# A change to a kernel

A Trainium2 kernel in Tile. Each change is traced through the code before it is run; then its result is given, and at the end why.

## The inputs

From the reference program:

~~~python
D_MODEL = 1024
BATCH = 1
SEQ = 1024
DEPTH = 2
QBLOCK = 128
WINDOW = 128
EPS = 1e-6
ROPE_THETA = 10000.0
MLA_HEADS = D_MODEL // 128
MLA_Q_RANK = D_MODEL // 4
MLA_KV_RANK = D_MODEL // 8
MLA_NOPE = 64
MLA_ROPE = 32
MLA_V = 64
SWA_HEADS = D_MODEL // 128
SWA_KV_HEADS = SWA_HEADS // 4
SWA_HEAD_DIM = 64
FOX_HEADS = D_MODEL // 64
FOX_HEAD_DIM = 64
FOX_WIDTH = FOX_HEADS * FOX_HEAD_DIM
FORGET_BIAS_INIT = 2.0
EVEN_WIDTH = MLA_HEADS * MLA_V + SWA_HEADS * SWA_HEAD_DIM
EVEN_SPLITS = (MLA_Q_RANK, MLA_KV_RANK, MLA_ROPE, SWA_HEADS * SWA_HEAD_DIM,
               SWA_KV_HEADS * SWA_HEAD_DIM, SWA_KV_HEADS * SWA_HEAD_DIM, EVEN_WIDTH)
ODD_SPLITS = (FOX_WIDTH, FOX_WIDTH, FOX_WIDTH, FOX_HEADS, FOX_WIDTH)
N_EVEN = (DEPTH + 1) // 2
N_ODD = DEPTH // 2
kernel_name = "hybrid_mla_swa_fox_gated"
_drawn_inputs = setup_inputs
def setup_inputs(seed: int = 0) -> dict:
    key = jax.random.key(seed)
    ks = jax.random.split(key, 16)
    f32 = jnp.float32
    def w(k, shape, fan_in):
        return jax.random.normal(k, shape, f32) * (fan_in ** -0.5)
    def gain(k, shape):
        return 1.0 + 0.05 * jax.random.normal(k, shape, f32)
    x = jax.random.normal(ks[0], (BATCH, SEQ, D_MODEL), f32)
    positions = jnp.broadcast_to(jnp.arange(SEQ, dtype=jnp.int32), (BATCH, SEQ))
    return {
        "x": x,
        "positions": positions,
        "e_g_in": gain(ks[1], (N_EVEN, D_MODEL)),
        "e_w_in": w(ks[2], (N_EVEN, D_MODEL, sum(EVEN_SPLITS)), D_MODEL),
        "e_g_q_a": gain(ks[3], (N_EVEN, MLA_Q_RANK)),
        "e_w_q_up": w(ks[4], (N_EVEN, MLA_Q_RANK, MLA_HEADS * (MLA_NOPE + MLA_ROPE)), MLA_Q_RANK),
        "e_g_kv_a": gain(ks[5], (N_EVEN, MLA_KV_RANK)),
        "e_w_kv_up": w(ks[6], (N_EVEN, MLA_KV_RANK, MLA_HEADS * (MLA_NOPE + MLA_V)), MLA_KV_RANK),
        "e_sinks": jax.random.normal(ks[7], (N_EVEN, SWA_HEADS), f32),
        "e_w_out": w(ks[8], (N_EVEN, EVEN_WIDTH, D_MODEL), EVEN_WIDTH),
        "o_g_in": gain(ks[9], (N_ODD, D_MODEL)),
        "o_w_in": w(ks[10], (N_ODD, D_MODEL, sum(ODD_SPLITS)), D_MODEL),
        "o_b_f": FORGET_BIAS_INIT + 0.5 * jax.random.normal(ks[11], (N_ODD, FOX_HEADS), f32),
        "o_w_out": w(ks[12], (N_ODD, FOX_WIDTH, D_MODEL), FOX_WIDTH),
        "g_final": gain(ks[13], (D_MODEL,)),
    }
def setup_inputs(seed=0):
    import zlib
    import numpy as np
    out = dict(_drawn_inputs(seed))
    spreads = {}
    factors = {'e_g_in': 3.949, 'e_g_q_a': 8.0, 'e_g_kv_a': 8.0, 'e_sinks': 64.0, 'o_g_in': 2.691}
    for name, (base, spread) in spreads.items():
        noise = np.random.default_rng([zlib.crc32(name.encode()), seed]).standard_normal(out[name].shape)
        drawn = base * np.exp(spread * noise) if base else spread * noise
        out[name] = __import__('jax').numpy.asarray(drawn.astype(out[name].dtype))
    for name, factor in factors.items():
        out[name] = (out[name] * factor).astype(out[name].dtype)
    return out
~~~

## The kernel

This version passes the check below. Parts that the changes do not touch are left out, as marked.

~~~python
# ... lines 1 to 4 stand in the diff
from concourse import mybir
from concourse._compat import with_exitstack
from concourse.masks import make_identity
F32 = mybir.dt.float32
F32R = mybir.dt.float32r
I32 = mybir.dt.int32
BF16 = mybir.dt.bfloat16
AF = mybir.ActivationFunctionType
ALU = mybir.AluOpType
P = 128
S = 1024
D = 1024
NB = S // P
KC = D // P
EPS = 1e-6
BIG = 3.0e38
TWO_PI_INV = 0.15915494309189535
MAGIC = 12582912.0
C1 = 6.28125
C2 = 0.0019350051879882812
C3 = 3.019915981956753e-07
# ... lines 26 to 38 stand in the diff
@with_exitstack
def trunk(ctx, tc, x, positions, e_g_in, e_w_in, e_g_q_a, e_w_q_up, e_g_kv_a, e_w_kv_up,
          e_sinks, e_w_out, o_g_in, o_w_in, o_b_f, o_w_out, g_final, out):
    nc = tc.nc
    x, out = x[0], out[0]
    w0, wq_up, wkv_up, wo0 = e_w_in[0], e_w_q_up[0], e_w_kv_up[0], e_w_out[0]
    w1, wo1 = o_w_in[0], o_w_out[0]
    EQ = nc.sync
    cp = ctx.enter_context(tc.tile_pool(name="cp", bufs=1))
    sb = ctx.enter_context(tc.tile_pool(name="sb", bufs=2))
    ps = ctx.enter_context(tc.tile_pool(name="ps", bufs=2, space=bass.MemoryType.PSUM))
    dr = ctx.enter_context(tc.tile_pool(name="dr", bufs=1, space=bass.MemoryType.DRAM))
    TAGS = {"hh": (2, 16384), "hl": (2, 16384),
            "wr": (4, 2048), "wh": (3, 2048), "wl": (3, 2048),
            "qh": (2, 4096), "ql": (2, 4096), "kh": (2, 4096), "kl": (2, 4096), "kx": (2, 4096),
            "r0": (4, 2048), "r1": (4, 4096),
            "ph": (3, 2048), "pl": (3, 2048), "v": (3, 4096), "ld": (2, 4096),
            "gt": (4, 2048), "og": (2, 2048), "ob": (2, 2048), "ge": (2, 2048),
            "sm": (32, 16), "bs": (2, 1024)}
    BANKS = {"pj": 2, "s": 2, "t": 3, "o": 1}
# ... lines 59 to 61 left out
        bufs, size = TAGS[tag]
# ... lines 63 to 68 left out
    def pst(tag, n=512):
        count[0] += 1
        t = ps.tile([P, 512], F32, tag=tag, name=f"{tag}{count[0]}", bufs=BANKS[tag])
        return t[:, :n]
    def split(hi, lo, src, gain=None):
# ... lines 74 to 76 left out
        else:
# ... lines 78 to 80 left out
            return a.ins, b.ins
# ... lines 82 to 84 left out
    def mm3(o, ah, al, bh, bl, first, last):
        nc.tensor.matmul(out=o, lhsT=ah, rhs=bh, start=first, stop=False)
        nc.tensor.matmul(out=o, lhsT=ah, rhs=bl, start=False, stop=False)
        nc.tensor.matmul(out=o, lhsT=al, rhs=bh, start=False, stop=last)
    def inv_rms(ssq, n, width):
        a, y, t = (sbt("sm", [n]) for _ in range(3))
# ... lines 91 to 97 left out
        for _ in range(3):
# ... lines 99 to 102 left out
    def square_sum(src, acc, vector=False):
# ... lines 104 to 108 left out
    def load_cols(dst, pieces, k0, kn):
        at = 0
        for w, a, b in pieces:
            nc.sync.dma_start(out=dst[:, :, at:at + b - a],
                              in_=w[k0 * P:(k0 + kn) * P, a:b].rearrange("(k p) c -> p k c", p=P))
            at += b - a
    def weights(pieces):
        parts = []
        for k0 in (0, 4):
            raw = sbt("wr", [4, P])
            load_cols(raw, pieces, k0, 4)
# ... lines 120 to 124 left out
    def token_weights(pieces, cuts, tags_h, tags_l):
        n = sum(b - a for _, a, b in pieces)
        parts = []
        for (k0, kn), th, tl in zip(cuts, tags_h, tags_l):
            wh, wl = sbt(th, [kn, n], F32R), sbt(tl, [kn, n], F32R)
            step = 512 // n
            for k in range(0, kn, step):
                m = min(step, kn - k)
                raw = sbt("wr", [m, n])
                load_cols(raw, pieces, k0 + k, m)
                split_sb(wh[:, k:k + m, :], wl[:, k:k + m, :], raw)
            parts += [(wh[:, k, :], wl[:, k, :]) for k in range(kn)]
        return parts, n
    def token_project(blk, hT, parts, acc):
        hh, hl = hT[blk // 4]
# ... lines 140 to 156 stand in the diff
    def norm_T(blocks, hT, gcol):
        hh, hl = hT
        made = []
        for k in range(KC):
            t = pst("t" if k % 2 else "s")
            for b in range(4):
                nc.tensor.transpose(out=t[:, b * P:(b + 1) * P], in_=blocks[b](k), identity=ident)
            made.append(split(hh[:, k, :], hl[:, k, :], t, gains[:, gcol + k:gcol + k + 1]))
        return made
    def new_hT():
        return (sbt("hh", [KC, 512], F32R), sbt("hl", [KC, 512], F32R))
    def gate_evac(gts, scratch=None):
        def evac(hf, acc):
            e = sbt("ge", [512])
            nc.scalar.activation(out=e, in_=acc, func=AF.Tanh, scale=0.5)
            if scratch is None:
                gts[hf] = sbt("gt", [512])
            to = gts[hf] if scratch is None else e
            nc.vector.scalar_tensor_tensor(out=to, in0=e, scalar=1.0, in1=acc, op0=ALU.add, op1=ALU.mult)
            if scratch is not None:
                nc.sync.dma_start(out=scratch[hf], in_=e)
        return evac
    A, B = slice(0, 64), slice(64, 128)
    def stack_q(qa, qb):
        def evac(hf, acc):
            c = slice(hf * 512, (hf + 1) * 512)
            for q, hi, lo in ((qa, A, B), (qb, B, A)):
                nc.scalar.copy(out=q[hi, c], in_=acc[hi])
                nc.vector.tensor_tensor(out=q[lo, c], in0=acc[hi], in1=q[hi, c].bitcast(F32),
                                        op=ALU.subtract)
        return evac
    def stack_k(ka, kb, kx):
        def evac(hf, acc):
            c = slice(hf * 512, (hf + 1) * 512)
            for k, own, other in ((ka, A, B), (kb, B, A)):
                nc.scalar.copy(out=k[own, c], in_=acc[own])
                nc.scalar.copy(out=k[other, c], in_=acc[own])
                nc.vector.tensor_tensor(out=kx[own, c], in0=acc[own], in1=k[own, c].bitcast(F32),
                                        op=ALU.subtract)
        return evac
    def stacked_logits(s, q, k, kx, d, qc, kc):
        own = B if d else A
        nc.tensor.matmul(out=s, lhsT=q[:, qc], rhs=k[:, kc], start=True, stop=False)
        nc.tensor.matmul(out=s, lhsT=q[own, qc], rhs=kx[own, kc], start=False, stop=True)
    def o_evac(O, odd, ot):
        tmp = sbt("ob", [512])
        mine, other = (B, A) if odd else (A, B)
        nc.scalar.copy(out=tmp[mine], in_=O[other])
        nc.vector.tensor_tensor(out=ot[mine], in0=O[mine], in1=tmp[mine], op=ALU.add)
    def gated_store(ot, gt, G, ogs, chunk):
        GS.tensor_tensor(out=ot, in0=ot, in1=gt, op=ALU.mult)
        if chunk < KC - 1:
# ... lines 209 to 213 left out
    def normalise(row, rc, scale=0.5, engine=nc.gpsimd):
        engine.tensor_scalar(out=row, in0=row, scalar1=rc, scalar2=scale, op0=ALU.mult, op1=ALU.mult)
    def load_v(vscr, h):
        raw = sbt("ge", [NB, 64])
        nc.sync.dma_start(out=raw, in_=vscr[:, h * 64:(h + 1) * 64].rearrange("(b p) d -> p b d", p=P))
        v = sbt("v", [NB, P], F32R)
        hi, lo = (B, A) if h % 2 else (A, B)
# ... lines 221 to 227 stand in the diff
            L = (i + 1) * P
            row = sbt("r1" if G else "r0", [512 * (G + 1)])
            mn = None
            for u in range((L + 511) // 512):
                c0 = u * 512
                n = min(512, L - c0)
                s = pst("s", n)
                kc = slice(c0, c0 + n)
                diag = i // 4 == u
                logits(s, slice(i * P, (i + 1) * P), kc)
                if bias is not None:
                    add = bias()[:, kc]
                    if diag:
                        last_b = bias()[:, i * P:(i + 1) * P]
                        ME.tensor_tensor(out=last_b, in0=last_b, in1=tri, op=ALU.add)
                elif diag:
                    add = zrow[:, 512 - n:512]
                else:
                    add = zrow[:, 0:1].broadcast_to([P, n])
                nm = sbt("sm", [1])
                nc.vector.tensor_tensor_reduce(out=row[:, kc], in0=s, in1=add, scale=-scale,
# ... lines 249 to 254 stand in the diff
            nc.vector.reciprocal(out=den, in_=den)
            normalise(row[:, 0:L], den, engine=NORM(G, i % 4))
            if bias is None:
                st["rows"].append(row)
            else:
# ... lines 260 to 268 stand in the diff
                nc.tensor.transpose(out=t[:, b * P:(b + 1) * P], in_=rows[b][:, j * P:(j + 1) * P],
                                    identity=ident)
# ... lines 271 to 282 stand in the diff
        mn, den, es = (sbt("sm", [4]) for _ in range(3))
        for b in range(4):
            i = 4 * G + b
            lo_k = max(0, i - 1) * P
            n = (i + 1) * P - lo_k
            s = pst("s", n)
            logits(s, slice(i * P, (i + 1) * P), slice(lo_k, lo_k + n))
            r = row[:, b, 256 - n:]
# ... lines 291 to 293 left out
            nc.scalar.activation(out=r, in_=r, func=AF.Exp, scale=-1.0, bias=mn[:, b:b + 1],
                                 accum_out=den[:, b:b + 1])
            if b < 3:
                yield
        nc.scalar.activation(out=es, in_=mn, func=AF.Exp, bias=sinks[:, h:h + 1])
        nc.vector.tensor_tensor(out=den, in0=den, in1=es, op=ALU.add)
        nc.vector.reciprocal(out=den, in_=den)
        for b in range(4):
# ... lines 302 to 309 stand in the diff
            at = 0
            for jj in group:
                j = 4 * G + jj
                if j < 0:
                    continue
                first = at
                if jj >= 0:
                    nc.tensor.transpose(out=t[:, at:at + P], in_=row[:, jj, P:256], identity=ident)
                    at += P
                if jj < 3:
                    nc.tensor.transpose(out=t[:, at:at + P], in_=row[:, jj + 1, 0:P], identity=ident)
                    at += P
# ... lines 322 to 406 stand in the diff
    xrows = []
    for blk in range(4):
        r = sbt("r1", [D])
        nc.sync.dma_start(out=r, in_=x[blk * P:(blk + 1) * P, :])
        xrows.append(r)
# ... lines 412 to 423 left out
    p_ps = pst("pj", 32)
# ... lines 425 to 428 left out
    r_ang, r_k, r_kh, r_kl, r_r = (sbt(t, [NB, 16]) for t in ("gt", "ph", "ph", "pl", "gt"))
# ... lines 430 to 450 left out
    if ZA == 0:
        za, _ = token_weights([(w0, 0, 256)], [(0, 4), (4, 4)], ["qh", "qh"], ["ql", "ql"])
    for blk in range(4, NB):
        r = sbt(("ld", "ld", "kx", "kx")[blk - 4], [D])
        nc.sync.dma_start(out=r, in_=x[blk * P:(blk + 1) * P, :])
        xrows.append(r)
# ... lines 457 to 463 left out
    nc.gpsimd.affine_select(out=tri, in_=tri, pattern=[[-1, P]], compare_op=ALU.is_ge,
                            fill=-1e30, base=0, channel_multiplier=1)
# ... lines 466 to 469 left out
    nc.gpsimd.affine_select(out=d8, in_=d8, pattern=[[-1, 256]], compare_op=ALU.is_ge,
                            fill=1e30, base=P, channel_multiplier=1)
    nc.gpsimd.affine_select(out=d8, in_=d8, pattern=[[1, 256]], compare_op=ALU.is_ge,
                            fill=1e30, base=-1, channel_multiplier=-1)
    nsinks = cp.tile([P, 8], F32, name="nsinks")
    g_ps = pst("pj", 32)
# ... lines 476 to 483 left out
    ogs0 = dr.tile([KC, P, S], F32, name="ogs0")
    ogs1 = dr.tile([KC, P, S], F32, name="ogs1")
# ... lines 486 to 488 left out
    hT = []
    made = []
    behind = []
    for hf in range(2):
        rows = xrows[4 * hf:4 * hf + 4]
        ssq = sbt("sm", [4])
        for b in range(4):
            with ExitStack() as order:
                if hf and SQ_AFTER is not None:
                    order.enter_context(tc.issue_after(made[0][SQ_AFTER][1 if SQV(b) else 0]))
                square_sum(rows[b], ssq[:, b:b + 1], SQV(b))
        y = inv_rms(ssq, 4, D)
        for b in range(4):
            e = SC[b]
            if e == "A":
                nc.scalar.activation(out=rows[b], in_=rows[b], func=AF.Copy, scale=y[:, b:b + 1])
            elif e == "P":
                normalise(rows[b], y[:, b:b + 1], 1.0)
            else:
                nc.vector.tensor_scalar(out=rows[b], in0=rows[b], scalar1=y[:, b:b + 1], scalar2=None,
                                        op0=ALU.mult)
        hT.append(new_hT())
        with tc.manual_schedule(engines={mybir.EngineType.PE}) if hf == 0 and MANUAL else ExitStack():
            made.append(norm_T([lambda k, r=r: r[:, k * P:(k + 1) * P] for r in rows], hT[hf], 0))
    if ZA == 1:
        za, _ = token_weights([(w0, 0, 256)], [(0, 4), (4, 4)], ["qh", "qh"], ["ql", "ql"])
    with tc.issue_after(made[1][7][1]):
        nc.vector.tensor_scalar(out=nsinks, in0=sinks, scalar1=-1.0, scalar2=None, op0=ALU.mult)
    zb, _ = token_weights([(w0, 256, 416), (w0, VS, VS + 128)], [(0, 3), (3, 3), (6, 2)],
                          ["kh", "kh", "kx"], ["kl", "kl", "kx"])
    kpe = sbt("gt", [NB, 32])
    cqs, ssq_q, ssq_kv = [], [], []
    for hf in range(2):
        cq, ssq = sbt("r1", [4, 256]), sbt("sm", [4])
        for b in range(4):
            acc = pst("pj", 256)
            token_project(hf * 4 + b, hT, za, acc)
            nc.vector.tensor_copy(out=cq[:, b, :], in_=acc)
            square_sum(cq[:, b, :], ssq[:, b:b + 1])
        cqs.append(cq)
        ssq_q.append(ssq)
    wq = []
    for g in range(2):
        for k in range(2):
# ... lines 533 to 535 left out
            whi, wlo = sbt("ph", [4, P], F32R), sbt("pl", [4, P], F32R)
            wq.append((whi, wlo))
            for odd in range(2):
# ... lines 539 to 541 left out
                for at, a, n in ((nope, 0, 64), (pe, 64, 32), (pe + 32, 80, 16), (pe + 48, 64, 16)):
                    split_sb(hi[:, :, at:at + n], lo[:, :, at:at + n], src[:, :, a:a + n])
# ... lines 544 to 551 left out
    cT = [(sbt("qh", [S], F32R), sbt("ql", [S], F32R)) for _ in range(2)]
    for hf in range(2):
# ... lines 554 to 557 left out
        for c in range(2):
            t = pst("t")
# ... lines 560 to 562 left out
            cols = slice(hf * 512, (hf + 1) * 512)
            split(cT[c][0][:, cols], cT[c][1][:, cols], t, gains[:, 16 + c:17 + c])
    ckv = sbt("r1", [NB, P])
    for hf in range(2):
        ssq = sbt("sm", [4])
        for b in range(4):
            blk = hf * 4 + b
            acc = pst("s", 288)
            token_project(blk, hT, zb, acc)
# ... lines 572 to 577 left out
        ssq_kv.append(ssq)
    cT.append((sbt("kx", [S], F32R), sbt("kx", [S], F32R)))
    for hf in range(2):
        y = inv_rms(ssq_kv[hf], 4, 128)
        t = pst("t")
# ... lines 583 to 587 left out
        cols = slice(hf * 512, (hf + 1) * 512)
        split(cT[2][0][:, cols], cT[2][1][:, cols], t, gains[:, 18:19])
    csE, csO = sbt("r1", [S]), sbt("r1", [S])
    for hf in range(2):
        cols = slice(hf * 512, (hf + 1) * 512)
        b4 = slice(4 * hf, 4 * hf + 4)
        for m, dst in enumerate((csE, csO)):
# ... lines 595 to 602 left out
            t = pst("s")
            for b in range(4):
                nc.tensor.transpose(out=t[:, b * P:(b + 1) * P], in_=cs[:, b, :], identity=ident)
            nc.vector.tensor_copy(out=dst[:, cols], in_=t)
    kE, kO = [(sbt("kh", [S], F32R), sbt("kl", [S], F32R)) for _ in range(2)]
    for hf in range(2):
# ... lines 609 to 613 left out
        for i, (u, v) in enumerate(((a, cos), (b, sin), (b, cos), (a, sin))):
# ... lines 615 to 619 left out
        t = pst("s")
        for b in range(4):
            nc.tensor.transpose(out=t[:, b * P:(b + 1) * P], in_=kp[:, b, :], identity=ident)
        cols = slice(hf * 512, (hf + 1) * 512)
        split(kE[0][B, cols], kE[1][B, cols], t[B])
        split(kO[0][A, cols], kO[1][A, cols], t[A])
    def up_q(h):
        for hf in range(2):
            cols = slice(hf * 512, (hf + 1) * 512)
            acc = pst("pj")
            for c in range(2):
                mm3(acc, *(w[:, h % 4, :] for w in wq[2 * (h // 4) + c]), cT[c][0][:, cols], cT[c][1][:, cols],
                    c == 0, c == 1)
            st = sbt("r0", [512])
            nc.vector.tensor_tensor(out=st, in0=acc, in1=(csO if h % 2 else csE)[:, cols], op=ALU.mult)
            nc.sync.dma_start(out=qts[h, :, cols], in_=st)
    def up_k(pr):
        for hf in range(2):
            cols = slice(hf * 512, (hf + 1) * 512)
            acc = pst("pj")
            mm3(acc, wkh[:, pr * P:(pr + 1) * P], wkl[:, pr * P:(pr + 1) * P],
                cT[2][0][:, cols], cT[2][1][:, cols], True, True)
            st = sbt("r0", [512])
            nc.scalar.copy(out=st, in_=acc)
            nc.sync.dma_start(out=kts[pr, :, cols], in_=st)
    def up_v(blk):
        tok = slice(blk * P, (blk + 1) * P)
        acc = pst("s")
        mm3(acc, cT[2][0][:, tok], cT[2][1][:, tok], wkh[:, 512:1024], wkl[:, 512:1024], True, True)
        st = sbt("ob", [512])
        nc.scalar.copy(out=st, in_=acc)
        nc.sync.dma_start(out=vscr0[tok], in_=st)
    for pr in range(4):
        up_q(2 * pr)
        up_q(2 * pr + 1)
        up_k(pr)
        if pr < 2:
            for blk in range(4 * pr, 4 * pr + 4):
                up_v(blk)
    QH, KH, QE, KE, YQ = 1, 1, (lambda h: V_), (lambda h: V_), False
    def mla_prep(h, st):
        raw = sbt("ld", [S])
        nc.sync.dma_start(out=raw, in_=qts[h])
        st["q"] = sbt("qh", [S], F32R), sbt("ql", [S], F32R)
        for hf in range(QH):
            cols = slice(hf * (S // QH), (hf + 1) * (S // QH))
            split_sb(st["q"][0][:, cols], st["q"][1][:, cols], raw[:, cols], QE(hf))
            if YQ:
                yield
        k = kO if h % 2 else kE
        raw = sbt("ld", [S])
        r = B if h % 2 else A
        nc.sync.dma_start(out=raw[r], in_=kts[h // 2, r, :])
        for hf in range(KH):
            cols = slice(hf * (S // KH), (hf + 1) * (S // KH))
            split_sb(k[0][r, cols], k[1][r, cols], raw[r, cols], KE(hf))
            if YQ:
                yield
# ... lines 678 to 685 stand in the diff
    def mla_unit(h, G):
        st, pr, u = heads[h], pairs[h // 2], {}
        def logits(s, qc, kc):
            mm3(s, st["q"][0][:, qc], st["q"][1][:, qc], st["k"][0][:, kc], st["k"][1][:, kc], True, True)
        def done(O):
            if h % 2 == 0:
                pr.setdefault("ot", {})[G] = sbt("og", [512])
            o_evac(O, h % 2, pr["ot"][G])
            if h % 2:
                fill.need(f"gate{h // 2}", ready=lambda: pr["gt"][G] is not None)
# ... lines 696 to 702 stand in the diff
        for hf in range(2):
            gts[hf] = sbt("gt", [512])
# ... lines 705 to 711 stand in the diff
            fill.add(f"gate{pr}", gate_chunk([(w0, GATE0 + pr * P, GATE0 + (pr + 1) * P)], hT,
                                             pairs[pr]["gt"]), [("pv", "mla", h - 3, 1)] * (pr > 1))
        elif h < 7:
            fill.add(f"early{h // 2}", gate_chunk(swa_gate(h // 2), hT, None, sgs[h // 2]))
        for G in range(2):
            units.append(mla_unit(h, G))
    swa = {}
    chunks = [{"gt": [None, None]} for _ in range(4)]
    def swa_k():
# ... lines 721 to 727 stand in the diff
                           hT, stack_q(*chunks[c]["q"]))
    def swa_bias(c, d):
        sbias = sbt("bs", [256])
        nc.gpsimd.tensor_scalar(out=sbias, in0=d8, scalar1=-(2.0 ** -(c + 4 * d + 1)), scalar2=1.0,
                                op0=ALU.mult, op1=ALU.mult)
        chunks[c]["bias", d] = sbias
        yield
    def swa_unit(c, d, G):
        st, u = chunks[c], {}
        def logits(s, qc, kc):
            stacked_logits(s, st["q"][d], swa["k"][d], swa["kx"], d, qc, kc)
        def done(O):
            if d == 0:
                st.setdefault("ot", {})[G] = sbt("og", [512])
            o_evac(O, d, st["ot"][G])
            if d:
                fill.need(f"gate{4 + c}", ready=lambda: st["gt"][G] is not None)
# ... lines 745 to 762 stand in the diff
            for e in range(KC):
                raw = sbt("wr", [512])
                for src, at in rows_of(e):
                    m = src.shape[0]
                    nc.sync.dma_start(out=raw[at:at + m], in_=src[:, nh * 512:(nh + 1) * 512])
                split_sb(wh[:, e, :], wl[:, e, :], raw, nc.vector if e % 2 else nc.gpsimd)
        yield
    def out_proj(nh, blk, ogs, ots, wo, resid, dst):
# ... lines 771 to 781 left out
            parts += [(oh[:, e, :], ol[:, e, :]) for e in range(4)]
        r = sbt("gt", [512])
        nc.sync.dma_start(out=r, in_=resid[tok, nh * 512:(nh + 1) * 512])
        acc = pst("pj")
# ... lines 786 to 792 stand in the diff
        if e < 4:
            return [(wo0[e * P:(e + 1) * P, :], 0)]
        c = e - 4
        return [(wo0[512 + 64 * c:576 + 64 * c, :], 0), (wo0[768 + 64 * c:832 + 64 * c, :], 64)]
    wo, hT_next = [], []
    xa = [[], []]
    ssqs = [[cp.tile([P, 4], F32, name=f"ss{nh}{hf}") for hf in range(2)] for nh in range(2)]
    def next_norm(hf):
# ... lines 801 to 804 left out
        for b in range(4):
# ... lines 806 to 808 left out
            parts.append(lambda k, pa=pa: pa[k // 4][:, (k % 4) * P:(k % 4 + 1) * P])
        hT_next.append(new_hT())
        norm_T(parts, hT_next[hf], 8)
    def out0(nh, blk):
        if nh:
            xa[1].append(sbt("r0", [512]))
        elif blk % 2 == 0:
            pair = sbt(("qh", "ql", "kh", "kl")[blk // 2], [2, 512])
            xa[0].extend([pair[:, 0, :], pair[:, 1, :]])
        dst = xa[nh][blk]
        yield from out_proj(nh, blk, ogs0, chunks[3]["ot"], wo, x, dst)
        square_sum(dst, ssqs[nh][blk // 4][:, blk % 4:blk % 4 + 1])
        nc.sync.dma_start(out=x1s[blk * P:(blk + 1) * P, nh * 512:(nh + 1) * 512], in_=dst)
# ... lines 822 to 832 stand in the diff
    def values(g, tags_h, tags_l):
        pieces = [(w1, FV + 256 * g, FV + 256 * (g + 1))]
        cuts = [(0, 4), (4, 4)]
        if g == 0:
            pieces.append((w1, FF, FF + 16))
            cuts = [(0, 3), (3, 3), (6, 2)]
        parts, n = token_weights(pieces, cuts, tags_h, tags_l)
        for blk in range(NB):
            acc = pst("pj", n)
            token_project(blk, hT, parts, acc)
            vst = sbt("ge", [256])
            nc.scalar.copy(out=vst, in_=acc[:, 0:256])
            nc.sync.dma_start(out=vscr1[blk * P:(blk + 1) * P, 256 * g:256 * (g + 1)], in_=vst)
            if g == 0:
                nc.vector.tensor_tensor(out=flog[:, blk, :], in0=acc[:, 256:272], in1=bf_b, op=ALU.add)
            yield
    for g in range(4):
# ... lines 850 to 853 left out
        for _ in values(g, *tags):
            pass
# ... lines 856 to 869 left out
    for hf in range(2):
        t = pst("t")
# ... lines 872 to 876 left out
                                 op0=ALU.mult, op1=ALU.add)
    nc.vector.tensor_scalar(out=lc[0:16], in0=lc[0:16], scalar1=-8.0, scalar2=None, op0=ALU.mult)
    nc.sync.dma_start(out=lcs, in_=lc[0:16])
    fox = [{"gt": [None, None]} for _ in range(8)]
# ... lines 881 to 890 stand in the diff
        st["bias", h % 2] = sbt("ld", [S])
        nc.sync.dma_start(out=st["bias", h % 2], in_=lcs[h].partition_broadcast(P))
        yield
    def fox_unit(pr, d, G):
        st, u = fox[pr], {}
        def logits(s, qc, kc):
            stacked_logits(s, st["q"][d], st["k"][d], st["kx"], d, qc, kc)
        def done(O):
            if d == 0:
                st.setdefault("ot", {})[G] = sbt("og", [512])
            o_evac(O, d, st["ot"][G])
            if d:
                fill.need(f"fgate{pr}", ready=lambda: st["gt"][G] is not None)
                gated_store(st["ot"][G], st["gt"][G], G, ogs1, pr)
        def rows():
            if G:
                nc.sync.dma_start(out=st["bias", d][:, 0:512], in_=lcs[2 * pr + d, 0:512].partition_broadcast(P))
# ... lines 908 to 918 stand in the diff
            add_load(0)
# ... lines 920 to 939 stand in the diff
        for nh in range(2):
            cols = slice(nh * 512, (nh + 1) * 512)
            yield from out_proj(nh, blk, ogs1, fox[7]["ot"], wo1_parts, x1s, y[:, cols])
            square_sum(y[:, cols], ss[nh])
            yield
        nc.vector.tensor_tensor(out=ss[0], in0=ss[0], in1=ss[1], op=ALU.add)
        r = inv_rms(ss[0], 1, D)
        nc.vector.scalar_tensor_tensor(out=y, in0=y, scalar=r, in1=gfin[0], op0=ALU.mult, op1=ALU.mult)
# ... lines 948 to 955 stand in the diff
def kernel(**inputs):
    import concourse.bacc as _bacc
    from concourse.bass_utils import run_bass_kernel_spmd as _run
    nc = _bacc.Bacc("TRN2", target_bir_lowering=False, num_devices=1)
    arrays, args = {}, []
    for name in _INS:
        a = np.ascontiguousarray(inputs[name])
        arrays[f"in_{name}"] = a
        args.append(nc.dram_tensor(f"in_{name}", a.shape, mybir.dt.from_np(a.dtype), kind="ExternalInput").ap())
    args.append(nc.dram_tensor("out_y", (1, S, D), F32, kind="ExternalOutput").ap())
# ... lines 966 to 969 left out
~~~

## The check

Each version is built for the chip and then run in the instruction-level simulator with its race detector on. The run must end, and the outputs must be finite and agree with the reference within bounds. A version can fail by a data race, a semaphore race, a deadlock, NaN or inf, wrong values, a read of memory that it has not written, or a refusal by the build. The simulator fills memory that was never written with NaN and refuses most reads of bytes that still belong to an earlier tile. Tile gives a tile its slot at its first write; tiles of one tag take their slots in the order in which the code first writes them, while other ready work may be reordered; a deadlock over slots is found when the kernel is built.

## Change 1, to the kernel above

~~~diff
--- before.py
+++ after.py
@@ -1,4 +1,5 @@
 from contextlib import ExitStack
+from functools import partial
 import numpy as np
 import concourse.bass as bass
 import concourse.tile as tile
@@ -26,13 +27,13 @@
 PI_SAFE = 3.1415925
 INV_FREQ = [float(np.float32(1.0) / np.float32(10000.0 ** (2 * j / 32.0))) for j in range(16)]
 SQ_AFTER, SQV, SC, MANUAL, LATER, ZA = None, (lambda b: False), "PVVV", False, None, 0
-MLA_RATE, SWA_RATE, FOX_RATE = 0.15, 0.39, 0.28
-W1, W2, W3 = 1.0, (1.0, 1.0, 1.0, 1.0), 1.0
-HG = {2: (1, 0, 0)}
-HQ, HK = {}, {}
-def HH(h, pr):
-    return {i: ("at", "fox", 2 * pr + d, G, s) for i, (d, G, s) in h.items() if 2 * pr + d >= 0} if 0 <= pr < 7 else {}
 MEN = "gpsimd"
+W_FOX = {(0, 8): "TLMFLFTLMFLFTLMFLFTLMFLFMFFFMF", (1, 4): "TLFFMTFMTLFFMTFMTLFFMTFMTLFFMTF",
+         (0, 4): "TLMFTLFMTLFMTLFMFF", (1, 8): "TLFLFMTFMTLFLFMTFMTLFLFMTFMTLFLFMTF", (1, 0): "TFMTFFMTFMTFFMTFMTFFMTFMTFF", (0, 0): "TMFTFMFTMFTM"}
+W_MLA = {(0, 8): "TLMLTLMLFTLMLTLMLFMF", (1, 4): "TLFMTMTLMTFMTLMTMTLMTF",
+         (0, 4): "TLMTLFMTLMTLFM"}
+W_SWA = {None: "TLLMFTLLMF"}
+MAN0, MAN1 = False, True
 TC_KW = dict(schedule_with_timeline_sim=True)
 CQ, CKV, KPE, QS, KS, VS, GATE0 = 0, 256, 384, 416, 928, 1056, 1184
 FQ, FK, FV, FF, FG = 0, 1024, 2048, 3072, 3088
@@ -140,17 +141,14 @@
         c = slice((blk % 4) * P, (blk % 4 + 1) * P)
         for k, (wh, wl) in enumerate(parts):
             mm3(acc, hh[:, k, c], hl[:, k, c], wh, wl, k == 0, k == len(parts) - 1)
-    def project(pieces, hT, evac, holds={}):
+    def project(pieces, hT, evac):
         parts = weights(pieces)
         for hf in range(2):
             hh, hl = hT[hf]
+            acc = pst("pj")
             for k in range(KC):
-                if k % 4 == 0 and 2 * hf + k // 4 in holds:
-                    yield holds[2 * hf + k // 4]
-                if k == 0:
-                    acc = pst("pj")
                 mm3(acc, *parts[k], hh[:, k, :], hl[:, k, :], k == 0, k == KC - 1)
-                if k == 3:
+                if k < KC - 1:
                     yield
             evac(hf, acc)
             yield
@@ -221,7 +219,6 @@
         nc.scalar.copy(out=v[:, :, hi], in_=raw)
         LV.tensor_tensor(out=v[:, :, lo], in0=raw, in1=v[:, :, hi].bitcast(F32), op=ALU.subtract)
         return v
-    marks, last = {}, [None]
     def causal_rows(st, G, logits, scale, bias):
         st["rows"] = []
         for i in range(4 * G, 4 * G + 4) if bias is None else range(4 * G + 3, 4 * G - 1, -1):
@@ -249,6 +246,8 @@
                                                scalar=BIG if mn is None else mn, op0=ALU.add,
                                                op1=ALU.min, accum_out=nm)
                 mn = nm
+                if c0 + n < L:
+                    yield
             den = sbt("sm", [1])
             nc.scalar.activation(out=row[:, 0:L], in_=row[:, 0:L], func=AF.Exp, scale=-1.0, bias=mn,
                                  accum_out=den)
@@ -260,9 +259,15 @@
                 st["rows"].insert(0, row)
             yield
     def causal_pv(st, G, v, done):
-        rows = st["rows"]
-        O = pst("o")
-        for j in range(4 * G + 4):
+        rows, n, O = st["rows"], 4 * G + 4, []
+        def products(j, cols, ph, pl):
+            if j == 0:
+                O.append(pst("o"))
+            nc.tensor.matmul(out=O[0][:, cols], lhsT=v()[:, j, :], rhs=ph[:, cols], start=j == 0, stop=False)
+            nc.tensor.matmul(out=O[0][:, cols], lhsT=v()[:, j, :], rhs=pl[:, cols], start=False, stop=j == n - 1)
+            if j == n - 1:
+                done(O[0])
+        for j in range(n):
             t = pst("t")
             b0 = max(0, j - 4 * G)
             for b in range(b0, 4):
@@ -271,12 +276,7 @@
             cols = slice(b0 * P, 512)
             ph, pl = sbt("ph", [512], F32R), sbt("pl", [512], F32R)
             split(ph[:, cols], pl[:, cols], t[:, cols])
-            nc.tensor.matmul(out=O[:, cols], lhsT=v()[:, j, :], rhs=ph[:, cols], start=j == 0, stop=False)
-            last[0] = (nc.tensor.matmul(out=O[:, cols], lhsT=v()[:, j, :], rhs=pl[:, cols], start=False,
-                                          stop=j == 4 * G + 3).ins)
-            if j == 4 * G + 3:
-                done(O)
-            yield
+            yield partial(products, j, cols, ph, pl)
     def swa_rows(st, G, h, logits, sbias):
         row = sbt("r1", [4, 256])
         st["row"] = row
@@ -302,8 +302,17 @@
             normalise(row[:, b, P if 4 * G + b == 0 else 0:], den[:, b:b + 1], engine=NSWA(b))
         yield
     def swa_pv(st, G, v, done):
-        row = st["row"]
-        O = pst("o")
+        row, O = st["row"], []
+        def products(group, spans, ph, pl):
+            if group[0] == 0:
+                O.append(pst("o"))
+            for j, q0, f, n in spans:
+                for rhs, first in ((ph, True), (pl, False)):
+                    nc.tensor.matmul(out=O[0][:, q0:q0 + n], lhsT=v()[:, j, :], rhs=rhs[:, f:f + n],
+                                     start=first and j == 4 * G, stop=not first and j == 4 * G + 3,
+                                     skip_group_check=True)
+            if group[0] < 0:
+                done(O[0])
         for group in ((0, 2), (-1, 1, 3)):
             t = pst("t")
             spans = []
@@ -322,85 +331,80 @@
                 spans.append((j, max(jj, 0) * P, first, at - first))
             ph, pl = sbt("ph", [512], F32R), sbt("pl", [512], F32R)
             split(ph[:, :at], pl[:, :at], t[:, :at])
-            for j, q0, f, n in spans:
-                nc.tensor.matmul(out=O[:, q0:q0 + n], lhsT=v()[:, j, :], rhs=ph[:, f:f + n],
-                                 start=j == 4 * G, stop=False, skip_group_check=True)
-                mark = nc.tensor.matmul(out=O[:, q0:q0 + n], lhsT=v()[:, j, :], rhs=pl[:, f:f + n],
-                                        start=False, stop=j == 4 * G + 3, skip_group_check=True)
-            last[0] = mark.ins
-            if group[0] < 0:
-                done(O)
-            yield
+            yield partial(products, group, spans, ph, pl)
     class Filler:
         def __init__(self):
-            self.items, self.credit, self.rate, self.done = [], 0.0, 0.0, set()
-            self.held = {}
+            self.work, self.loads, self.done = [], [], set()
         def add(self, name, gen, after=()):
-            self.items.append((name, gen, after))
+            self.work.append((name, gen, after))
+        def load(self, name, gen, after=()):
+            self.loads.append((name, gen, after))
+        def free(self, items):
+            return items and all(a in self.done for a in items[0][2])
+        def ahead(self):
+            while self.free(self.loads):
+                name, gen, _ = self.loads.pop(0)
+                for _ in gen:
+                    pass
+                self.done.add(name)
         def step(self):
-            for name, gen, after in list(self.items):
-                if name in self.held and self.held[name] not in self.done:
-                    continue
-                if any(a not in self.done for a in after):
-                    return False
+            self.ahead()
+            if self.free(self.work):
                 try:
-                    with ExitStack() as order:
-                        if name in self.held and self.held[name] in marks:
-                            order.enter_context(tc.issue_after(marks[self.held[name]]))
-                        told = next(gen)
-                    if told:
-                        self.held[name] = told
-                    return True
+                    next(self.work[0][1])
                 except StopIteration:
-                    self.done.add(name)
-                    self.items.remove((name, gen, after))
-            return False
-        def tick(self, weight=1.0):
-            self.credit += self.rate * weight
-            while self.credit >= 1.0:
-                self.credit -= 1.0
-                self.step()
+                    self.done.add(self.work.pop(0)[0])
+                    self.step()
         def need(self, *names, ready=None):
             for name in names:
                 while name not in self.done and not (ready and ready()):
-                    self.credit -= 1.0
-                    if name in self.held:
-                        self.done.add(self.held[name])
-                    if not self.step():
-                        assert name in self.done, (name, self.items[0])
-            self.credit = max(self.credit, -2.0)
+                    self.ahead()
+                    if name not in self.done:
+                        assert self.free(self.work), (name, self.work[0], self.loads[:1])
+                        self.step()
         def drain(self):
-            while self.items:
-                self.done.update(self.held.values())
-                assert self.step() or not self.items, self.items[0]
-            self.credit = 0.0
+            while self.work or self.loads:
+                self.ahead()
+                assert self.free(self.work) or not self.work, self.work[0]
+                self.step()
     fill = Filler()
-    FOX_ORDER = [(0, 1), (0, 0), (1, 1), (1, 0)], [(0, 0), (1, 0), (0, 1), (1, 1)]
     UNIT_ORDER = [(0, 0), (0, 1), (1, 0), (1, 1)], [(0, 0), (1, 0), (0, 1), (1, 1)]
     def run_units(units):
+        pending = []
         def start(u):
             fill.need(*u["need"])
-            return u["rows"]()
-        rows = start(units[0])
-        for _ in rows:
-            fill.tick()
-        fill.done.add(("rows",) + units[0]["key"])
+            yield from u["rows"]()
+            fill.done.add(("rows",) + u["key"])
+        def turned(u):
+            for k, products in enumerate(u["pv"]()):
+                pending.append((products, u["key"] if k == u["steps"] - 1 else None))
+                yield
+        def multiply():
+            products, last = pending.pop(0)
+            products()
+            if last:
+                fill.done.add(("pv",) + last)
+                fill.ahead()
+        for _ in start(units[0]):
+            pass
         for i, u in enumerate(units):
-            fill.rate = u.get("rate", fill.rate)
-            nxt = start(units[i + 1]) if i + 1 < len(units) else iter(())
-            n = u["steps"]
-            for s, _ in enumerate(u["pv"]()):
-                for _ in range((s + 1) * 4 // n - s * 4 // n):
-                    next(nxt, None)
-                    fill.tick(W3)
-                marks[("at",) + u["key"] + (s,)] = last[0]
-                fill.done.add(("at",) + u["key"] + (s,))
-                fill.tick(W1 if s < n - 4 else W2[s - n + 4])
-            for _ in nxt:
-                fill.tick()
-            fill.done.add(("pv",) + u["key"])
-            if i + 1 < len(units):
-                fill.done.add(("rows",) + units[i + 1]["key"])
+            pv = turned(u)
+            rows = start(units[i + 1]) if i + 1 < len(units) else iter(())
+            for c in u["window"](units[i + 1] if i + 1 < len(units) else None):
+                if c == "T":
+                    next(pv, None)
+                elif c == "M" and pending:
+                    multiply()
+                elif c == "L":
+                    next(rows, None)
+                elif c == "F":
+                    fill.step()
+            for left in (pv, rows):
+                for _ in left:
+                    pass
+            fill.ahead()
+        while pending:
+            multiply()
     nc.scalar.preload_act_table_set("trig_and_small")
     posi = sbt("bs", [P], I32)[0:NB]
     EQ.dma_start(out=posi, in_=positions.rearrange("o (k p) -> (o k) p", p=P))
@@ -678,8 +682,8 @@
         st["k"] = k
         st["v"] = load_v(vscr0, h)
         yield
-    def gate_chunk(pieces, hT, gts, scratch=None, holds={}):
-        return project(pieces, hT, gate_evac(gts, scratch), holds)
+    def gate_chunk(pieces, hT, gts, scratch=None):
+        return project(pieces, hT, gate_evac(gts, scratch))
     heads = [{} for _ in range(8)]
     units = []
     pairs = [{"gt": [None, None]} for _ in range(4)]
@@ -696,7 +700,8 @@
                 gated_store(pr["ot"][G], pr["gt"][G], G, ogs0, h // 2)
         return {"rows": lambda: causal_rows(u, G, logits, 96.0 ** -0.5, None),
                 "pv": lambda: causal_pv(u, G, lambda: st["v"], done),
-                "key": ("mla", h, G), "steps": 4 * G + 4, "need": [f"prep{h}"], "rate": MLA_RATE}
+                "key": ("mla", h, G), "steps": 4 * G + 4, "need": [f"prep{h}"],
+                "chunks": 4 * G + 4, "window": lambda nx: W_MLA[G, nx["chunks"]]}
     def swa_gate(c):
         return [(w0, GATE0 + 512 + 64 * c, GATE0 + 576 + 64 * c), (w0, GATE0 + 768 + 64 * c, GATE0 + 832 + 64 * c)]
     def early_gate(c, gts):
@@ -705,7 +710,7 @@
             nc.sync.dma_start(out=gts[hf], in_=sgs[c, hf])
         yield
     for h in range(8):
-        fill.add(f"prep{h}", mla_prep(h, heads[h]),
+        fill.load(f"prep{h}", mla_prep(h, heads[h]),
                  [("rows", "mla", h - 2, 1)] * (h > 1) + [("pv", "mla", h - 3, 1)] * (h > 2))
         if h % 2 == 0:
             pr = h // 2
@@ -721,7 +726,9 @@
         swa["k"] = sbt("kh", [S], F32R), sbt("kl", [S], F32R)
         swa["kx"] = sbt("kx", [S], F32R)
         yield from project([(w0, KS, KS + P)], hT, stack_k(*swa["k"], swa["kx"]))
+    def swa_v():
         swa["v"] = [load_v(vscrs, 0), load_v(vscrs, 1)]
+        yield
     def swa_q(c):
         chunks[c]["q"] = sbt("qh", [S], F32R), sbt("ql", [S], F32R)
         yield from project([(w0, QS + 64 * c, QS + 64 * c + 64), (w0, QS + 256 + 64 * c, QS + 320 + 64 * c)],
@@ -745,18 +752,19 @@
                 gated_store(st["ot"][G], st["gt"][G], G, ogs0, 4 + c)
         return {"rows": lambda: swa_rows(u, G, c + 4 * d, logits, lambda: st["bias", d]),
                 "pv": lambda: swa_pv(u, G, lambda: swa["v"][d], done),
-                "key": ("swa", 2 * c + d, G), "steps": 2, "need": ["ks", f"qs{c}", f"bias{c}{d}"], "rate": SWA_RATE}
+                "key": ("swa", 2 * c + d, G), "steps": 2, "need": ["ks", "vs", f"qs{c}", f"bias{c}{d}"],
+                "chunks": 4, "window": lambda nx: W_SWA[None]}
     fill.add("ks", swa_k(), [("rows", "mla", 7, 1)])
+    fill.load("vs", swa_v(), [("pv", "mla", 6, 1)])
     for c in range(4):
         fill.add(f"qs{c}", swa_q(c), [("rows", "swa", 2 * c - 3, 1)] * (c > 1))
         for d in range(2):
-            fill.add(f"bias{c}{d}", swa_bias(c, d), [("rows", "swa", 2 * c + d - 2, 1)] * (c > 0))
-        fill.add(f"gate{4 + c}", early_gate(c, chunks[c]["gt"]) if c < 3 else
-                 gate_chunk(swa_gate(c), hT, chunks[c]["gt"]),
-                 [("pv", "swa", 2 * c - 3, 1) if c > 1 else ("pv", "mla", 2 * c + 5, 1)])
+            fill.load(f"bias{c}{d}", swa_bias(c, d), [("rows", "swa", 2 * c + d - 2, 1)] * (c > 0))
+        add, what = ((fill.load, early_gate(c, chunks[c]["gt"])) if c < 3 else
+                     (fill.add, gate_chunk(swa_gate(c), hT, chunks[c]["gt"])))
+        add(f"gate{4 + c}", what, [("pv", "swa", 2 * c - 3, 1) if c > 1 else ("pv", "mla", 2 * c + 5, 1)])
         for d, G in UNIT_ORDER[c == 3]:
             units.append(swa_unit(c, d, G))
-    fill.rate = MLA_RATE
     def load_wo(rows_of, halves):
         halves += [new_hT() for _ in range(2)]
         for nh, (wh, wl) in enumerate(halves):
@@ -786,7 +794,7 @@
         wh, wl = wo[nh]
         for e in range(KC):
             mm3(acc, *parts[e], wh[:, e, :], wl[:, e, :], e == 0, e == KC - 1)
-            if e == 3:
+            if e < KC - 1:
                 yield
         nc.vector.tensor_tensor(out=dst, in0=acc, in1=r, op=ALU.add)
     def rows0(e):
@@ -822,11 +830,12 @@
         if nh == 1 and blk % 4 == 3:
             next_norm(blk // 4)
         yield
-    fill.add("wo0", load_wo(rows0, wo))
+    fill.load("wo0", load_wo(rows0, wo), ["qs3", "gate7"])
     for nh in range(2):
         for blk in range(NB):
-            fill.add(f"out0{nh}{blk}", out0(nh, blk), [("pv", "swa", 7, blk // 4)])
-    run_units(units)
+            fill.add(f"out0{nh}{blk}", out0(nh, blk), ["wo0", ("pv", "swa", 7, blk // 4)])
+    with tc.manual_schedule(engines={mybir.EngineType.PE}) if MAN0 else ExitStack():
+        run_units(units)
     fill.drain()
     hT = hT_next
     flog = sbt("gt", [NB, 16])
@@ -881,10 +890,10 @@
     def fox_qk(pr):
         st = fox[pr]
         st["q"] = sbt("qh", [S], F32R), sbt("ql", [S], F32R)
-        yield from project([(w1, FQ + pr * P, FQ + (pr + 1) * P)], hT, stack_q(*st["q"]), HH(HQ, pr - 1))
+        yield from project([(w1, FQ + pr * P, FQ + (pr + 1) * P)], hT, stack_q(*st["q"]))
         st["k"] = sbt("kh", [S], F32R), sbt("kl", [S], F32R)
         st["kx"] = sbt("kx", [S], F32R)
-        yield from project([(w1, FK + pr * P, FK + (pr + 1) * P)], hT, stack_k(*st["k"], st["kx"]), HH(HK, pr - 1))
+        yield from project([(w1, FK + pr * P, FK + (pr + 1) * P)], hT, stack_k(*st["k"], st["kx"]))
     def fox_load(h):
         st = fox[h // 2]
         st["v", h % 2] = load_v(vscr1, h)
@@ -908,11 +917,12 @@
             yield from causal_rows(u, G, logits, 0.125, lambda: st["bias", d])
         return {"rows": rows,
                 "pv": lambda: causal_pv(u, G, lambda: st["v", d], done),
-                "key": ("fox", 2 * pr + d, G), "steps": 4 * G + 4, "need": [f"qk{pr}", f"load{2 * pr + d}"], "rate": FOX_RATE}
+                "key": ("fox", 2 * pr + d, G), "steps": 4 * G + 4, "need": [f"qk{pr}", f"load{2 * pr + d}"],
+                "chunks": 4 * G + 4, "window": lambda nx: W_FOX[G, nx["chunks"] if nx else 0]}
     units = []
     for pr in range(8):
         def add_load(h):
-            fill.add(f"load{h}", fox_load(h),
+            fill.load(f"load{h}", fox_load(h),
                      [("rows", "fox", h - 2, 1)] * (h > 1) + [("pv", "fox", h - 3, 1)] * (h > 2))
         if pr == 0:
             fill.add("qk0", fox_qk(0))
@@ -920,20 +930,20 @@
         add_load(2 * pr + 1)
         if pr < 7:
             fill.add(f"qk{pr + 1}", fox_qk(pr + 1), [("rows", "fox", 2 * pr - 1, 1)] * (pr > 0))
-        fill.add(f"fgate{pr}", gate_chunk([(w1, FG + pr * P, FG + (pr + 1) * P)], hT, fox[pr]["gt"], None, HH(HG, pr)),
+        fill.add(f"fgate{pr}", gate_chunk([(w1, FG + pr * P, FG + (pr + 1) * P)], hT, fox[pr]["gt"]),
                  [("pv", "fox", 2 * pr - 3, 1)] * (pr > 1))
         if pr < 7:
             add_load(2 * pr + 2)
         for d, G in UNIT_ORDER[pr == 7]:
             units.append(fox_unit(pr, d, G))
     wo1_parts = []
-    fill.add("wo1", load_wo(lambda e: [(wo1[e * P:(e + 1) * P, :], 0)], wo1_parts))
+    fill.load("wo1", load_wo(lambda e: [(wo1[e * P:(e + 1) * P, :], 0)], wo1_parts), ["fgate7"])
     gfin = []
     def final_gain():
         gfin.append(sbt("kx", [D]))
         nc.sync.dma_start(out=gfin[0], in_=g_final.partition_broadcast(P))
         yield
-    fill.add("gfin", final_gain(), [("rows", "fox", 13, 1)])
+    fill.load("gfin", final_gain(), [("rows", "fox", 13, 1)])
     def out1(blk):
         y = sbt(("qh", "ql", "kh", "kl")[blk % 4], [D])
         ss = [sbt("sm", [1]) for _ in range(2)]
@@ -948,8 +958,9 @@
         nc.sync.dma_start(out=out[blk * P:(blk + 1) * P, :], in_=y)
         yield
     for blk in range(NB):
-        fill.add(f"out1{blk}", out1(blk), [("pv", "fox", 15, blk // 4)])
-    run_units(units)
+        fill.add(f"out1{blk}", out1(blk), ["wo1", "gfin", ("pv", "fox", 15, blk // 4)])
+    with tc.manual_schedule(engines={mybir.EngineType.PE}) if MAN1 else ExitStack():
+        run_units(units)
     fill.drain()
 _INS = ["x", "positions", "e_g_in", "e_w_in", "e_g_q_a", "e_w_q_up", "e_g_kv_a", "e_w_kv_up", "e_sinks",
         "e_w_out", "o_g_in", "o_w_in", "o_b_f", "o_w_out", "g_final"]
~~~

### Trace

1. The diff, hunk by hunk.
 - `partial` is imported. Rates are replaced by window strings, `MAN0=False`, `MAN1=True`.
 - `project`: `acc` (tag `pj`) is taken at k=0, and it yields after every k<7.
 - `causal_rows`: one more yield per 512 columns.
 - `causal_pv`, `swa_pv`: yield deferred `products`. `O` (tag `o`, one bank) is taken inside the first product. Tags `t` (3), `ph` and `pl` (3 each).
 - `Filler`: splits into `work` and `loads`. `run_units` follows the strings.
 - `swa_v`: separated from `swa_k`. Preps, biases, early gates, `wo0`, `wo1` and `gfin` become loads.
 - `out_proj`: yields after each e<7.
 - Both `run_units` calls are wrapped; only the FoX one gets `manual_schedule` on PE.

2. Can the deferred `O` mix two units? `pending` is FIFO. Product j=0 of the next unit comes after j=n-1 of the previous one, which calls `done(O[0])` and so the evacuation. The next matmul takes the `o` bank after those reads. Each unit has its own `O` list, and `partial` binds j, cols, ph, pl by value. The start flag stays on j=0, whose cols are 0:512 because b0=0, and stop stays on the last j. This closes.

3. SWA products: group (0,2) comes first. j=4G starts with the span at q0=0, and its `start` clears the bank's bits. The Trainium skill's PSUM page says later writes without the flag overwrite where the bit is clear and add where it is set, so columns first touched by j=2 or j=-1 remain right. Group (-1,1,3) calls `done`. The order matches the old loop.

4. Do `ph`/`pl` run out? FoX (1,4) has 8 T and 7 M, leaving 1 pending. (0,8) has 4 T and 6 M, so 1+4-6 ends at 0, the spare M being skipped by `and pending`. At most 2 are pending after a T, against 3 slots. Closed by the count.

5. Are rows finished before their transposes? After the string, `for left in (pv, rows)` exhausts both, so `st["rows"]` is full before the next unit's `causal_pv` reads it. `("rows",)+key` is added at exhaustion, before the next window.

6. Do `need` assertions hold? `load{h}` wants rows (h-2,1) and pv (h-3,1). For h=15, first needed in the window of (7,0,0), rows 13 are done and pv 12 precedes by more than one unit. `vs` wants pv mla 6,1, multiplied during the windows of head 7. `ks` wants rows mla 7,1, complete when its window begins. `qk{pr+1}` stands behind `fgate{pr-1}`, whose pv (2(pr-1)-3,1) is older. `wo0` waits on `qs3` and `gate7`, and the `out0` items come after it. No assertion fires on the printed lines.

7. Keys of the windows. MLA goes 0,1,0,1, then SWA with 4 chunks: (0,8), (1,4) exist. FoX pairs 0-6 alternate (0,8), (1,4). Pair 7 uses `UNIT_ORDER[1]` = (0,0),(1,0),(0,1),(1,1), giving (0,4), (0,8), (1,8), (1,0). All exist.

8. Slots of row tiles when PE keeps code order. FoX pair 7, (0,4): both units use `r0`, 4 slots. T0 reads rows 0..3 for j=0, after which row 0 is free because j=1 starts at b0=1. The first L follows T0, so it gets that slot; L2 follows T1. This one works.

9. The same for (1,8), unit (0,1) followed by (1,1). Both use `r1`, TAGS gives 4 slots, and all four hold unit (0,1)'s rows. b0 = max(0, j-4): j=0..4 all read row 0, so the first `r1` slot comes free only after the fifth T (j=4). The string is `T LFLF M T FM T LFLF M T FM T...`. First L: logits matmul into `s` bank one, then `tensor_tensor_reduce(out=row[:, kc], in0=s...)`, the first write of the new row i=7. It needs an `r1` slot. Second L: c0=512, `s` bank two, reduce into the same row. Both banks stay held, since their readers cannot run.

10. Does PE reach j=4? After T for j=0,1,2 the third L follows: row i=6, c0=0, `s = pst("s", n)`. `BANKS["s"]` is 2, so its matmul needs the bank of the first L, freed by that L's reduce, which waits for an `r1` slot, which waits for the j=4 transpose. In code order j=3 and j=4 come after this matmul. The cycle: s3 matmul, reduce of s1, release of row 0, transpose j=4, PE order behind s3.

11. Could anything break the cycle? Without `manual_schedule` PE could take j=3 and j=4 first, since `t` has 3 banks and the transposes need no `s`. That is how the old code, with the same four slots and a next row begun at s=1, stayed alive. With `MAN1 = True` the wrapper names PE over all of FoX `run_units`. Its body is not printed; its name and use read as fixing that engine's order to the code's. Reordering on VectorE does not help, as no `r1` slot exists. No other `r1` user holds or frees a slot here: `fox_load` uses `ld`, `ge`, `v`, and `out1` uses `qh` to `kl`.

12. Would MLA-to-SWA meet the same? In the window of (mla,7,1), `swa_rows` takes `r1` while four MLA rows hold it, but `MAN0` is False, so PE may reorder there.

13. Other pairs: (0,8) writes `r1` rows after the last G=1 unit's transposes, and (1,4) writes `r0` rows while `r1` is read. Both close under fixed order.

14. Weighing: sums, start flags and dependencies hold. The slot cycle in pair 7's (1,8) window does not depend on timing if PE order is fixed, and the build would find it before any run. The remaining doubt is what `manual_schedule` enforces. The forecast is a deadlock at build.

Verdict before the run: it deadlocks (chance of passing: 24 in 100).

### Result

The version deadlocked.

~~~text
DeadlockException: Deadlock detected!
Tile gt3354_13495 (needed by I-13496, InstDMACopy from kernel.py::792) is waiting for a slot of tag 'gt' of pool 'sb' (bufs=4); all of that tag's slots are held by gt3188_12948, gt3248_13119, gt3279_13228, gt3329_13398.
Tile wh3324_13385 (needed by I-13388, InstTensorCopy from kernel.py::84) is waiting for a slot of tag 'wh' of pool 'sb' (bufs=3); all of that tag's slots are held by wh3246_13112, wh3274_13215, wh3277_13221.
Tile r13253_13144 (needed by I-13149, InstCustomDveAnt from kernel.py::245) is waiting for a slot of tag 'r1' of pool 'sb' (bufs=4); all of that tag's slots are held by r13179_12918, r13192_12958, r13223_13054, r13232_13078.
Tile wr3367_13563 (needed by I-13566, InstDMACopy from kernel.py::785) is waiting for a slot of tag 'wr' of pool 'sb' (bufs=4); all of that tag's slots are held by wr3323_13384, wr3326_13390, wr3348_13481, wr3351_13487.
Tile s3267_13193 (needed by I-13194, InstMatmult from kernel.py::197) is waiting for a slot of tag 's' of pool 'ps' (bufs=2); all of that tag's slots are held by s3254_13145, s3256_13153.
If the tiles on a line above must be live at the same time, raise bufs= for their tag or give some of them another tag.
  line 977, in kernel: with tile.TileContext(nc, **TC_KW) as tc:
~~~

## Trying a fix

Steps 9 to 11 found it: I-13149 awaits an `r1` slot; s3254 and s3256 hold both `s` banks, blocking I-13194 before the fifth T. The `gt`, `wh`, `wr` lines queue behind PE. Only the new `(1, 8)` string needs repair: each L pair must follow a row's last transpose.

~~~diff
--- before.py
+++ after.py
@@ -30,5 +30,5 @@
 MEN = "gpsimd"
 W_FOX = {(0, 8): "TLMFLFTLMFLFTLMFLFTLMFLFMFFFMF", (1, 4): "TLFFMTFMTLFFMTFMTLFFMTFMTLFFMTF",
-         (0, 4): "TLMFTLFMTLFMTLFMFF", (1, 8): "TLFLFMTFMTLFLFMTFMTLFLFMTFMTLFLFMTF", (1, 0): "TFMTFFMTFMTFFMTFMTFFMTFMTFF", (0, 0): "TMFTFMFTMFTM"}
+         (0, 4): "TLMFTLFMTLFMTLFMFF", (1, 8): "TFMTFMTFMTFMTLFLFMTLFLFMTLFLFMTLFLF", (1, 0): "TFMTFFMTFMTFFMTFMTFFMTFMTFF", (0, 0): "TMFTFMFTMFTM"}
 W_MLA = {(0, 8): "TLMLTLMLFTLMLTLMLFMF", (1, 4): "TLFMTMTLMTFMTLMTMTLMTF",
          (0, 4): "TLMTLFMTLMTLFM"}
~~~

The fifth to eighth T each free one `r1` row, and each is now followed by the two L of one new row. The counts stay at 8 T, 8 L, 7 M and 12 F, with one product pending at most, so `ph` and `pl` fit. The first `out1` steps keep their order. The risk is a second slot cycle in `gt` or `wh` behind the first, since part of `out_proj` is left out; the printed numbers look like mere queueing. Chance of passing: 85 in 100.

The patched version passed the check.

The run confirms that the new `(1, 8)` string cures the fault under the check, though the patched version was not run on a chip. It gives up starting the next unit's rows among the first four T's. The cause's "each L pair must follow a row's last transpose" is too strict: two `s` banks can hold the first pair's logits before the fifth T. By the same count the third L must follow the fifth T, the fifth L the sixth T, and the seventh L the seventh T. That the `gt` and `wh` lines merely queue rests partly on left-out lines.

## Why change 1 failed

The rule comes from the check's slot rules and the message: a tile takes its slot at its first write, and a slot is free only after its tile's last use. Where that use runs on an engine held to code order, it must stand ahead of any instruction of the same engine that waits for the slot, directly or through another engine's work. Before the change PE was not pinned, so the j=4 transposes, behind the logits matmuls of row i=6 in the code, could go first.

On a chip. The build stops while the instructions are being ordered, so no program exists and nothing reaches a chip.

The trace in hindsight. Steps 9 and 10 decided it. Step 3 is false in "columns first touched by j=2 or j=-1": the j=-1 span starts at q0=0 and covers 128 columns that j=4G, covering 0 to 256, has already written. Only jj=2, covering 256 to 512, touches new columns. Step 1 is loose in "one more yield per 512 columns": the new yield comes only between two chunks of a row, so once in a G=1 row and never in a G=0 row. Step 11 took the effect of `manual_schedule` from its name; the result bears it out. Step 12 lets the hand-over from MLA to SWA pass because PE may reorder there. The patched version keeps that hand-over and passes the check.

To carry over. When a change pins an engine to code order, look for instructions of that engine that wait, directly or through other tiles, for a slot whose last use stands later on the same engine. In this kernel, walk each window string used at a hand-over between two units that share a row tag. For each old row, count the transposes before it is freed against the logits matmuls that the `s` banks can hold meanwhile.
